# A change to a kernel

A Trainium2 kernel in Tile. Each change is traced through the code before it is run; then its result is given, and at the end why.

## The inputs

From the reference program:

~~~python
D_MODEL = 1024
BATCH = 1
SEQ = 256
DEPTH = 2
HEAD_DIM = 64
N_MOBA_HEADS = 8
N_FOX_HEADS = 8
N_ATTN_HEADS = N_MOBA_HEADS + N_FOX_HEADS
ATTN_WIDTH = N_ATTN_HEADS * HEAD_DIM
ROPE_DIMS = HEAD_DIM // 4
ROPE_THETA = 500000.0
MOBA_BLOCK = 256
MOBA_TOPK = 3
MOBA_QCHUNK = 64
FOX_QBLOCK = 128
FOX_BIAS_MEAN = 2.0
D_RNN = 1280
N_RNN_BLOCKS = 10
RNN_BLOCK_W = D_RNN // N_RNN_BLOCKS
CONV_WIDTH = 4
RG_C = 8.0
D_FF = 2816
N_EXPERTS = 8
TOP_K = 2
D_EXPERT = 3584
MOE_BLOCK = 256
N_EVEN_LAYERS = (DEPTH + 1) // 2
N_ODD_LAYERS = DEPTH // 2
NORM_EPS = 1e-6
kernel_name = "hybrid_moba_fox_rglru_moe"
~~~

The reference program's inputs, by name, type and shape:

~~~text
x: float32 [1, 256, 1024]
c: float32 [1, 1024]
w_ada: float32 [2, 1024, 6144]
b_ada: float32 [2, 6144]
norm_g: float32 [2, 4, 1024]
attn_w_in: float32 [1, 1024, 3080]
fox_b_f: float32 [1, 8]
attn_w_out: float32 [1, 1024, 1024]
ffn_w_gate: float32 [1, 1024, 2816]
ffn_w_up: float32 [1, 1024, 2816]
ffn_w_down: float32 [1, 2816, 1024]
lru_w_in: float32 [1, 1024, 2560]
lru_conv_w: float32 [1, 4, 1280]
lru_conv_b: float32 [1, 1280]
lru_w_a: float32 [1, 10, 128, 128]
lru_b_a: float32 [1, 1280]
lru_w_x: float32 [1, 10, 128, 128]
lru_b_x: float32 [1, 1280]
lru_lambda: float32 [1, 1280]
lru_w_out: float32 [1, 1280, 1024]
moe_w_router: float32 [1, 1024, 8]
moe_b_router: float32 [1, 8]
moe_w_gate: float32 [1, 8, 1024, 3584]
moe_w_up: float32 [1, 8, 1024, 3584]
moe_w_down: float32 [1, 8, 3584, 1024]
~~~

## The kernel

This version passes the check below. Parts that the changes do not touch are left out, as marked.

~~~python
from contextlib import ExitStack
import concourse.bass as bass
import concourse.tile as tile
from concourse.bass import ds
from concourse import mybir
from concourse._compat import with_exitstack
F32 = mybir.dt.float32
F32R = mybir.dt.float32r
BF16 = mybir.dt.bfloat16
U32 = mybir.dt.uint32
I32 = mybir.dt.int32
AF = mybir.ActivationFunctionType
ALU = mybir.AluOpType
AX = mybir.AxisListType
PSUM = bass.MemoryType.PSUM
P = 128
D = 1024
S = 256
KT = 8
EPS = 1e-6
NEG = -1.0e30
N_RNN = 10
N_EXP = 8
N_CH = 7
SUB = 1024
N_RAW = 6
N_SPLIT = 8
DENSE_AHEAD = 6
WARM = (14, 4, 2)
SM_SPEC = [
# ... lines 31 to 35 left out
SM = {}
# ... lines 37 to 40 left out
SM_COLS = _o
CAPS = [192, 128, 128, 64, 64, 64, 64]
def phases(chunks):
    out, prev = [], None
    for u, c in chunks:
        out += [(u, c, 0), (u, c, 1)]
        if prev:
            out.append((*prev, 2))
        prev = (u, c)
    return out + [(*prev, 2)]
def moe_phases():
    full = phases([(u, c) for u in (0, 2, 3) for c in range(N_CH)])
    full += [(1, c, w) for c in range(N_CH) for w in range(3)]
    narrow = phases([(u, c) for u in range(4, 8) for c in range(N_CH)])
    lead, b, n4 = 3 * N_CH + 3, 9 * N_CH, 3 * N_CH
    out, done = [], 0
    for i, ph in enumerate(full):
        out.append(ph)
        want = max(0, i + 1 - lead) * n4 // (b - lead) if i < b else n4 + (i + 1 - b) * 8 // 3
        out += narrow[done:want]
        done = max(done, want)
    return out + narrow[done:]
MOE_PHASES = moe_phases()
WIDE_FROM = MOE_PHASES.index((1, 0, 0))
def dense_plan():
    def ada(layer, s):
        return [("ada", layer, s, j) for j in range(KT)]
    def mix(main, fill):
        out, nf = [], len(fill) // 2
        nm = len(main) // 2
        done = 0
        for i in range(nm):
            out += main[2 * i:2 * i + 2]
            want = min(nf, -(-(i + 1) * nf * 6 // (nm * 5)))
            while done < want:
                out += fill[2 * done:2 * done + 2]
                done += 1
        return out + fill[2 * done:]
    plan = []
    for i in range(4):
        plan += [("ada", 0, w, 2 * i + j) for w in (1, 0) for j in range(2)]
        plan += [("v", h, i) for h in range(2)]
    att = []
    for h in range(8):
        att += [("q", h), ("k", h)]
    att += [("wo", p, "raw") for p in range(8)]
    late = ada(0, 2) + ada(0, 4) + ada(0, 3) + ada(0, 5)
    plan += att[:8] + mix(att[8:16], late[:8]) + mix(att[16:], late[8:])
    ffn = []
    for c in range(6):
        n = 4 if c < 5 else 2
        ffn += [("fg", 4 * c + j) for j in range(n)]
        ffn += [("fu", 4 * c + j) for j in range(n)]
        ffn += [("fd", 4 * c + j) for j in range(n)]
    plan += mix(ffn, ada(1, 1) + ada(1, 0) + ada(1, 2) + ada(1, 4) + ada(1, 3))
    lru = []
    for n in range(10):
        if n in (2, 6):
            lru.append(("ax", n // 4))
        lru.append(("lu", n))
    lru += [("ax", 2)] + [("lg", n) for n in range(10)] + [("lo", n) for n in range(10)]
    a5 = ada(1, 5)
    plan += lru[:20] + a5[:2] + lru[20:24] + a5[2:4] + lru[24:28]
    plan += a5[4:6] + lru[28:30] + a5[6:] + lru[30:] + [("pad",)]
    assert len(plan) % 2 == 0
    return plan
@with_exitstack
def trunk_kernel(ctx, tc, xin, cbc, sm_d, at_d, wd, wm, out, stage=9):
    nc = tc.nc
    ctx.enter_context(tc.manual_schedule())
    V, A, T, G, SY = nc.vector, nc.scalar, nc.tensor, nc.gpsimd, nc.sync
    const = ctx.enter_context(tc.tile_pool(name="const", bufs=1))
    raws = ctx.enter_context(tc.tile_pool(name="raws", bufs=N_RAW))
    hl = ctx.enter_context(tc.tile_pool(name="hl", bufs=1))
    tmp = ctx.enter_context(tc.tile_pool(name="tmp", bufs=2))
    ps = ctx.enter_context(tc.tile_pool(name="ps", bufs=1, space=PSUM))
    def bank(tag, bufs=1, dt=F32, shape=(P, 512)):
        return ps.tile(list(shape), dt, name=tag, tag=tag, bufs=bufs)
    def wbank():
        return bank("B", 4)
    x = const.tile([P, 2, D], F32, name="x")
    sm = const.tile([P, SM_COLS], F32, name="sm")
    pd = ExitStack()
    poolD = pd.enter_context(tc.tile_pool(name="poolD", bufs=1))
    cond = poolD.tile([P, D], F32, name="cond")
    modc = const.tile([P, 96], F32, name="modc")
    mhalf = const.tile([P, 2], F32, name="mhalf")
    G.memset(mhalf, -0.5)
    def C(name):
        o, w = SM[name]
        return sm[:, o:o + w]
    ident = C("ident")
    class Stream:
        def __init__(s, pages, kinds):
            s.pages, s.kinds = pages, kinds
            s.dma_at = 0
            s.at = 0
            s.raw = {}
            s.ready = []
            s.live = 0
            s.spare, s.cap, s.act = [], DENSE_AHEAD, True
            s.free, s.used, s.split = list(range(N_SPLIT)), [], 0
        def load(s):
            while s.dma_at < len(s.pages):
                if s.live < N_RAW:
                    make = None
                    tiles = [raws.tile([P, 2 * SUB], F32, name="raw")]
# ... lines 148 to 191 left out
        def over(s, page):
            make = s.raw[page][0]
            if make is None:
                s.live -= 1
            elif 2 * page + 2 < make[1]:
                s.spare.append(make)
            elif len(make) > 2:
                make[3].append(make[2])
        def pair(s, i, dt=F32, names=("raw", "raw")):
            return [hl.tile([P, SUB], dt, name=n, tag=f"{t}{i}") for n, t in zip(names, ("whi", "wlo"))]
        def lend_pair(s, last, then=None):
            i = s.free.pop()
            s.spare.append((lambda: s.pair(i), last, i, s.free if then is None else then))
        def release(s, n):
            for i, page in s.used[:n]:
                if i is not None:
                    s.free.append(i)
                    s.split -= 1
                if page is not None:
                    s.over(page)
            del s.used[:n]
        def fill(s, cap=None, ada=2):
# ... lines 214 to 228 left out
            s.load()
        def next(s, want=None):
            while not s.ready:
                s.step()
            w = s.ready.pop(0)
            assert want is None or w[2][0] == want, (w[2], want)
            return w
        def done(s, n=1, ada=2):
            s.release(n)
            s.fill(ada=ada)
# ... lines 239 to 244 left out
    def ranked(r, i):
        def get():
            if r not in regs:
                regs[r] = SY.value_load(regs["perm"][0:1, r:r + 1], min_val=0, max_val=N_EXP - 1)
            return wm[ds(regs[r], 1), i]
        return get
# ... lines 251 to 257 left out
    def mods(layer, which):
        o = layer * 48 + which * 8
        return modc[:, o:o + 8], C("ada_b")[:, o:o + 8]
    def norm_g(layer, i):
        o = (layer * 4 + i) * 8
        return C("norm_g")[:, o:o + 8]
    def pre_mod(layer, sc, sh, gi, ab=None, c=slice(0, 8)):
        a, b = ab or [const.tile([P, 8], F32, name=n, bufs=1) for n in ("modA", "modB")]
        m, bias = mods(layer, sc)
        V.scalar_tensor_tensor(a[:, c], m[:, c], 1.0, bias[:, c], op0=ALU.add, op1=ALU.add)
        V.tensor_tensor(a[:, c], a[:, c], norm_g(layer, gi)[:, c], op=ALU.mult)
        m, bias = mods(layer, sh)
        V.tensor_tensor(b[:, c], m[:, c], bias[:, c], op=ALU.add)
        return a, b
    rows = {}
    gcol = {}
    def gate_cols(layer, which, gi):
        g = gcol["g"] = tmp.tile([P, 8], F32, name="gcol", bufs=1)
        m, bias = mods(layer, which)
        V.tensor_tensor(g, m, bias, op=ALU.add)
        V.tensor_tensor(g, g, norm_g(layer, gi), op=ALU.mult)
    def gate_steps(pool, tag):
        g = gcol["g"]
        grow = rows["g"] = pool.tile([P, D], F32, name="grow", tag=tag, bufs=1)
        for h in range(2):
            b = wbank()
            for k in range(4):
                T.matmul(b[:, k * P:(k + 1) * P], g[:, h * 4 + k:h * 4 + k + 1].to_broadcast([P, P]),
                         ident, start=True, stop=True)
                yield
            A.activation(grow[:, h * 512:(h + 1) * 512], b, AF.Copy)
    def gate_rows():
        for _ in gate_steps(const, "grow"):
            pass
    def rstd(parts):
        v = tmp.tile([P, 1], F32, name="var", bufs=4)
        V.scalar_tensor_tensor(v, parts[:, 0:1], EPS, parts[:, 1:2], op0=ALU.add, op1=ALU.add)
        r = tmp.tile([P, 1], F32, name="rstd", bufs=4)
        G.tensor_tensor(r, v, mhalf[:, 0:1], op=ALU.pow)
        return r
    def sumsq(src_halves):
        parts = tmp.tile([P, 2], F32, name="parts", bufs=4)
        for h in range(2):
            sq = tmp.tile([P, 512], BF16, name="sq", bufs=1)
            A.activation(sq, src_halves[h], AF.Square, scale=1.0 / 32, accum_out=parts[:, h:h + 1])
        return parts
    def new_xs():
        return const.tile([P, 2, D], F32, name="xs", tag="xs", bufs=1)
    def pre_norm(tt, xs):
        r = rstd(sumsq([x[:, tt, :512], x[:, tt, 512:]]))
        for h in range(2):
            c = slice(h * 512, (h + 1) * 512)
            V.tensor_scalar(xs[:, tt, c], x[:, tt, c], r, None, op0=ALU.mult)
        return r
    def post_norm(tt, y):
        r = rstd(sumsq(y))
        yg = tmp.tile([P, D], F32, name="yg", bufs=1)
        for h in range(2):
            V.tensor_tensor(yg[:, h * 512:(h + 1) * 512], y[h], rows["g"][:, h * 512:(h + 1) * 512],
                            op=ALU.mult)
        for h in range(2):
            c = slice(h * 512, (h + 1) * 512)
            V.scalar_tensor_tensor(x[:, tt, c], yg[:, c], r, x[:, tt, c], op0=ALU.mult, op1=ALU.add)
    def transposes(xs, tt, banks):
        for k in range(KT):
            T.transpose(banks[k // 2][:, (k % 2) * 256 + tt * P:(k % 2) * 256 + (tt + 1) * P],
                        xs[:, tt, k * P:(k + 1) * P], ident)
    def split(hi, lo, v32, act=False):
        if act:
            A.activation(hi, v32, AF.Copy)
        else:
            V.tensor_copy(hi, v32)
        V.tensor_tensor(lo, v32, hi.bitcast(F32), op=ALU.subtract)
    def new_hT():
        return [const.tile([P, KT, S], F32R, name=n, tag=n, bufs=1) for n in ("hThi", "hTlo")]
    def make_hT(banks, a, b, pool, hT, ks=range(KT), act=False):
        for k in ks:
            v32 = pool.tile([P, S], F32, name="v32", bufs=2)
            A.activation(v32, banks[k // 2][:, (k % 2) * 256:(k % 2) * 256 + 256], AF.Identity,
                         scale=a[:, k:k + 1], bias=b[:, k:k + 1])
            split(hT[0][:, k], hT[1][:, k], v32, act)
        return hT
    def mm3(o, lh, ll, rh, rl, start, stop):
        T.matmul(o, lh, rh, start=start, stop=False)
        T.matmul(o, lh, rl, start=False, stop=False)
        T.matmul(o, ll, rh, start=False, stop=stop)
    def wstat(o, w, hi, lo):
        wh, wl = w[:2]
        for k in range(KT):
            c = slice(k * P, (k + 1) * P)
            mm3(o, wh[:, c], wl[:, c], hi[:, k], lo[:, k], k == 0, k == KT - 1)
    def y_banks():
        return [[bank("y0"), bank("y1")], [bank("t", 2), bank("t", 2)]]
    def down(Y, tt, yh, yl, w, start, stop):
        for h in range(2):
            c = slice(h * 512, (h + 1) * 512)
            mm3(Y[tt][h], yh, yl, w[0][:, c], w[1][:, c], start, stop)
    def warm(b, w, n):
        for _ in range(n):
            T.matmul(b, w[:, :P], w[:, :512], start=True, stop=True)
    def finish(Y, last, nxt, bridge=None):
        for tt in range(2):
            for h in range(2):
                c = slice(h * 512, (h + 1) * 512)
                for i, (w, yh, yl, st) in enumerate(last):
                    mm3(Y[tt][h], yh(tt), yl(tt), w[0][:, c], w[1][:, c], st, i == len(last) - 1)
        for tt in range(2):
            post_norm(tt, Y[tt])
        if not nxt:
            return None, None
        rs = []
        xs, banks = new_xs(), [wbank() for _ in range(4)]
        warm(banks[3], *(bridge or (last[-1][0][0], WARM[0])))
        for tt in range(2):
            rs.append(pre_norm(tt, xs))
            transposes(xs, tt, banks)
        return banks, rs
    def store():
        SY.dma_start(out.rearrange("(t p) d -> p t d", p=P), x)
    pa = ExitStack()
    poolA = pa.enter_context(tc.tile_pool(name="poolA", bufs=1))
    qk, qk32 = {}, {}
    for j in range(8):
        for kind in "qk":
            qk[kind, j] = poolA.tile([P, S], F32, name=f"{kind}{j}")
    v32 = poolA.tile([P, 2, D], F32, name="vall")
    idsel = poolA.tile([P, 8], F32, name="idsel")
    c8 = poolA.tile([P, S], F32, name="c8")
    pb = ExitStack()
    poolH = pb.enter_context(tc.tile_pool(name="poolH", bufs=1))
    at = poolH.tile([P, 640], F32, name="at")
# ... lines 389 to 396 left out
    for tt in range(2):
# ... lines 398 to 403 left out
        for _ in range(4):
# ... lines 405 to 424 left out
        for tt in range(2):
# ... lines 426 to 430 left out
    wf_hi = poolH.tile([P, KT, 72], F32R, name="wf_hi")
    wf_lo = poolH.tile([P, KT, 72], F32R, name="wf_lo")
# ... lines 433 to 438 left out
    def rope(kind, j):
        q32 = qk32.pop((kind, j))
        rb = wbank()
        T.matmul(rb[:, :S], rot, q32, start=True, stop=True)
        t2 = poolH.tile([P, S], F32, name="rt2", bufs=2)
        V.tensor_tensor(t2, rb[:, :S], sinT, op=ALU.mult)
        G.tensor_tensor(q32, q32, cosT, op=ALU.mult)
        V.tensor_tensor(qk[kind, j], t2, q32, op=ALU.add)
    s8 = const.tile([P, N_RNN], F32, name="s8")
    s4 = const.tile([P, N_RNN], F32, name="s4")
    def forget():
# ... lines 450 to 452 left out
        z, za, ones8 = [poolH.tile([72, S], F32, name=n) for n in ("fz", "fza", "ones8")]
        e1, e2, e3, msk = [poolH.tile([P, N_RNN], F32, name=n) for n in ("e1", "e2", "e3", "msk")]
# ... lines 455 to 461 left out
        A.activation(e1, e1, AF.Exp, scale=-1.0)
        A.activation(za, za, AF.Exp, scale=-1.0)
        V.tensor_scalar(e2, e1, 1.0, None, op0=ALU.add)
        A.activation(za, za, AF.Ln, bias=1.0)
        A.activation(s8, e2, AF.Ln)
        yield
        V.scalar_tensor_tensor(z, z, 0.0, za, op0=ALU.min, op1=ALU.subtract)
        V.tensor_scalar(e2, e2, -1.0, None, op0=ALU.add)
        V.tensor_scalar(z, z, -8.0, None, op0=ALU.mult)
        V.tensor_scalar(msk, e2, 0.0, None, op0=ALU.is_equal)
        V.tensor_tensor_scan(c8[:72], ones8, z, 0.0, op0=ALU.mult, op1=ALU.add)
        V.tensor_tensor(e3, e2, msk, op=ALU.add)
        yield
        V.reciprocal(e3, e3)
        V.tensor_tensor(s8, s8, e1, op=ALU.mult)
        V.tensor_tensor(s8, s8, e3, op=ALU.mult)
        V.tensor_tensor(e1, e1, msk, op=ALU.mult)
        V.tensor_tensor(s8, s8, e1, op=ALU.add)
        yield
        V.tensor_scalar(e2, lam, -1.0, 0.0, op0=ALU.mult, op1=ALU.max)
        V.tensor_tensor(s8, s8, e2, op=ALU.add)
        V.tensor_scalar(s4, s8, 4.0, None, op0=ALU.mult)
        V.tensor_scalar(s8, s8, -8.0, None, op0=ALU.mult)
        yield
    ADA_QK = [0, 0, 1, 1, 1, 0, 1, 1, 1, 2, 2, 1, 1, 1, 1, 1]
    ADA_SCORE = [2, 0, 1, 1, 2, 2, 3, 1, 3, 1]
    ADA_OUT = [0, 2, 1, 1, 1, 2, 0, 2, 0, 1]
    pend, fox = None, forget()
    for i in range(16):
# ... lines 491 to 494 left out
        if j < 4:
            qk32[kind, j] = poolH.tile([P, S], F32, name="qk32", tag="v32", bufs=2)
# ... lines 497 to 507 left out
    poolB = pb.enter_context(tc.tile_pool(name="poolB", bufs=1))
    mask = C("mask")
    pt4 = const.tile([P, 4, 384], F32, name="pt4", tag="hThi", bufs=1)
    def scores(p):
        q, k = qk["q", p], qk["k", p]
        mx = poolB.tile([P, 4], F32, name="mx", bufs=2)
        pr2 = poolB.tile([P, 2, 384], F32, name="pr", bufs=3)
        res = [pr2[:, hh] for hh in range(2)]
        sb = [wbank() for _ in range(2)]
        for tt in range(2):
# ... lines 518 to 532 left out
    def exps(res, mx):
        sums = poolB.tile([P, 4], F32, name="sums", bufs=2)
        for hh in range(2):
            for tt in range(2):
                c = slice(0, P) if tt == 0 else slice(P, 384)
                j = hh * 2 + tt
                A.activation(res[hh][:, c], res[hh][:, c], AF.Exp, scale=0.125, bias=mx[:, j:j + 1],
                             accum_out=sums[:, j:j + 1])
        return sums
    def norms(sums):
        dg = poolB.tile([P, 4, P], F32, name="dg", bufs=2)
        for j in range(4):
            G.tensor_scalar(dg[:, j], ident, sums[:, j:j + 1], None, op0=ALU.mult)
        return dg
    def turn(p, res, dg):
        for hh in range(2):
            pr = res[hh]
            b = wbank()
            T.matmul(b[:, 0:P], pr[:, P:2 * P], dg[:, 2 * hh + 1], start=True, stop=True)
            T.matmul(b[:, P:2 * P], pr[:, 0:P], dg[:, 2 * hh], start=True, stop=True)
            T.matmul(b[:, 2 * P:3 * P], pr[:, 2 * P:3 * P], dg[:, 2 * hh + 1], start=True, stop=True)
            A.activation(pt4[:, 2 * (p % 2) + hh], b[:, :384], AF.Copy)
    def heads_out(p):
        b = wbank()
        for kt in range(2):
            n = 256 - kt * P
            for hh in range(2):
                c = p * P + hh * 64
                T.matmul(b[hh * 64:hh * 64 + 64, :n], v32[:, kt, c:c + 64],
                         pt4[:, 2 * (p % 2) + hh, kt * 256:kt * 256 + n], start=kt == 0, stop=kt == 1)
        o = poolB.tile([P, S], F32, name="o", bufs=3)
        A.activation(o, b[:, :S], AF.Copy)
        return o
    def out_proj(p, o, w, end):
        for tt in range(2):
            for h in range(2):
                T.matmul(Y[tt][h], o_of(o)(tt), w[3][:, h * 512:h * 512 + 512], start=p == 0, stop=end)
    Y = y_banks()
    def o_of(t):
        return lambda tt: t[:, (1 - tt) * P:(2 - tt) * P]
# ... lines 573 to 597 left out
    banks, _ = finish(Y, [], stage > 1, (w[3], 4))
# ... lines 599 to 605 left out
    poolH = pa.enter_context(tc.tile_pool(name="poolF", bufs=1))
# ... lines 607 to 609 left out
    Y = y_banks()
    for c in range(6):
# ... lines 612 to 618 left out
        for j in range(n):
            w = ws.next("fu")
            wstat(bs[j][:, S:], w, hi, lo)
            sg = poolH.tile([P, S], F32, name="sg", bufs=2)
            A.activation(sg, bs[j][:, :S], AF.Silu)
            a32 = poolH.tile([P, S], F32, name="a32", bufs=2)
            V.tensor_tensor(a32, sg, bs[j][:, S:], op=ALU.mult)
            ah = poolH.tile([P, S], F32R, name="ah", bufs=5)
            al = poolH.tile([P, S], F32R, name="al", bufs=5)
# ... lines 628 to 630 left out
        def part(t):
            return lambda tt: t[:, tt * P:(tt + 1) * P]
# ... lines 633 to 653 left out
    def lend(make, last):
        ws.spare.append((make, len(plan) + 2 * last))
    def spare(tag, w=2 * SUB, pool=None, bufs=1):
        return (pool or poolM).tile([P, w], F32, name="raw", tag=tag, bufs=bufs)
    pa = ExitStack()
    poolR = pa.enter_context(tc.tile_pool(name="poolR", bufs=1))
    conv = poolR.tile([P, N_RNN, S], F32, name="conv")
    rg, aa = [[poolR.tile([P, 5, S], F32, name=f"{t}{g}", tag=f"{t}{g}") for g in range(2)]
# ... lines 662 to 664 left out
    ge = poolR.tile([P, N_RNN, S], F32, name="ge")
    cw, cb_ = C("conv_w"), C("conv_b")
    axw = []
    def conv_step(n, b):
        u = b[:, :S]
        cv = conv[:, n]
        A.activation(cv, u, AF.Identity, scale=cw[:, 30 + n:31 + n], bias=cb_[:, n:n + 1])
        for j in (2, 1, 0):
            sft = 3 - j
            V.scalar_tensor_tensor(cv[:, sft:], u[:, :S - sft], cw[:, j * 10 + n:j * 10 + n + 1], cv[:, sft:],
                                   op0=ALU.mult, op1=ALU.add)
    chl = {}
    def conv_split(n):
        ch = poolR.tile([P, S], F32R, name="ch", bufs=2)
        cl = poolR.tile([P, S], F32R, name="cl", bufs=2)
        split(ch, cl, conv[:, n], True)
        chl[n] = ch, cl
    def gates_mm(n):
        w = axw[n // 4]
        b = wbank()
        ch, cl = chl.pop(n)
        for g in range(2):
            c = slice((n % 4) * 256 + g * P, (n % 4) * 256 + g * P + P)
            mm3(b[:, g * S:(g + 1) * S], w[0][:, c], w[1][:, c], ch, cl, True, True)
        return b
    def gates_act(n, b):
        A.activation(rg[n // 5][:, n % 5], b[:, :S], AF.Sigmoid, bias=C("rb_a")[:, n:n + 1])
        ig = poolR.tile([P, S], F32, name="ig", bufs=2)
        A.activation(ig, b[:, S:], AF.Sigmoid, bias=C("rb_x")[:, n:n + 1])
        V.tensor_tensor(conv[:, n], conv[:, n], ig, op=ALU.mult)
        if n in (3, 7, 9):
            ws.done()
    ys = {}
    def recur(g):
        r, a_, c = rg[g], aa[g], conv[:, 5 * g:5 * g + 5]
        A.activation(r, r, AF.Sqrt)
        V.scalar_tensor_tensor(r, a_, 1.0, r, op0=ALU.add, op1=ALU.mult)
        V.tensor_tensor(r, r, c, op=ALU.mult)
        V.memset(a_[:, :, 0:1], 0.0)
        V.tensor_tensor_scan(*[t.rearrange("p n s -> p (n s)") for t in (c, a_, r)], 0.0,
                             op0=ALU.mult, op1=ALU.add)
    def gated(a, z):
        g = a // 5
        if a % 5 == 0:
            ys[g] = [poolR.tile([P, 5, S], F32R, name="y", tag=f"{t}{g}") for t in ("rg", "aa")]
        V.tensor_tensor(conv[:, a:z], conv[:, a:z], ge[:, a:z], op=ALU.mult)
        split(*[t[:, a - 5 * g:z - 5 * g] for t in ys[g]], conv[:, a:z], True)
    def exp_tanh(f, dst, scale, g):
        for i in range(5):
            n = 5 * g + i
            A.activation(dst[g][:, i], rg[g][:, i], f, scale=scale[:, n:n + 1])
    def gelu(n):
        A.activation(ge[:, n:n + 2], gbk.pop(n).rearrange("p (a b) -> p a b", a=2), AF.Gelu_apprx_tanh)
# ... lines 718 to 761 left out
        for _ in range(2):
            ws.lend_pair(len(plan) + 2 * 30)
    gated(8, 10)
    Y = y_banks()
# ... lines 766 to 770 left out
        def part(t):
            return lambda tt: t[:, tt * P:(tt + 1) * P]
# ... lines 773 to 783 left out
    def router(tt, banks):
        t = slice(tt * P, (tt + 1) * P)
        if not tt:
            rsb["h"] = poolR.tile([P, KT, S], F32, name="h32", tag="ge")
# ... lines 788 to 799 left out
        for tt in range(2):
# ... lines 801 to 809 left out
    poolM = pa.enter_context(tc.tile_pool(name="poolM", bufs=1))
    xsp = [poolM.tile([P, 2, D], F32R, name=n, tag=n) for n in ("xhi", "xlo")]
# ... lines 812 to 817 left out
    p1 = poolM.tile([P, 2, 8], F32, name="p1")
    wt = poolM.tile([P, 2, 8], F32, name="wt")
    iota, iota8 = C("iota"), C("iota8")
    lT = poolM.tile([8, S], F32, name="lT", tag="PT", bufs=4)
    A.activation(lT, lb[:8, 256:], AF.Copy)
    for tt in range(2):
        T.matmul(lb[:, tt * 8:tt * 8 + 8], lT[:, tt * P:(tt + 1) * P], ident[:8, :8], start=True, stop=True)
    def tokens_lo(tt):
        V.scalar_tensor_tensor(xsp[1][:, tt], x[:, tt], rx[tt], xsp[0][:, tt].bitcast(F32),
                               op0=ALU.mult, op1=ALU.subtract)
    for tt in range(2):
        A.activation(xsp[0][:, tt], x[:, tt], AF.Copy, scale=rx[tt])
    lg = poolM.tile([P, 2, 8], F32, name="lg")
    m8 = poolM.tile([P, 2, 8], F32, name="m8")
    ix = poolM.tile([P, 2, 8], U32, name="ix")
    ixf = poolM.tile([P, 2, 8], F32, name="ixf")
    g2 = poolM.tile([P, 2, 2], F32, name="g2")
    oh0 = poolM.tile([P, 2, 8], F32, name="oh0")
    sel = poolM.tile([P, 2, 8], BF16, name="sel")
    utri = poolM.tile([P, P], BF16, name="utri")
    one = poolM.tile([P, 1], BF16, name="one")
# ... lines 839 to 843 left out
    for tt in range(2):
        V.max(m8[:, tt], lg[:, tt])
    for tt in range(2):
# ... lines 847 to 851 left out
    V.tensor_tensor(sel, oh0, wt, op=ALU.add)
# ... lines 853 to 863 left out
    def column(t, e):
        return lambda tt: t[:, tt, e:e + 1]
    rest = []
    def extra():
        if not rest:
            rest.append(poolM.tile([P, SUB], F32, name="extra", tag="half"))
        return rest[0]
    def gather(items, cols, units, new_bank=lambda: bank("t", 2), taken={}):
        pp = poolM.tile([P, 2, 256], F32R, name="pp", tag="pp", bufs=1)
        o = 0
        offs = []
        for col, n, base in items:
            offs.append(o)
            V.scalar_tensor_tensor(pp[:, :, o:o + n], iota[:, :n].unsqueeze(1).to_broadcast([P, 2, n]),
                                   float(base), col(slice(0, 2)).to_broadcast([P, 2, n]), op0=ALU.add,
                                   op1=ALU.is_equal)
            o += n
        assert o == 256
        res, spans = [], []
        xr = None
        for i in cols:
            n = items[i][1]
            if n == 64:
                if xr is None:
                    w = sum(items[j][1] for j in cols if items[j][1] == 64)
                    if w == 256:
                        xr = const.tile([P, KT, w], F32, name="xTc", tag="hTlo", bufs=1)
                    else:
                        xr = extra()[:, :512].rearrange("p (k s) -> p k s", k=KT)
                    spans.append((offs[i], w, None))
                at = offs[i] - spans[-1][0]
                res.append(xr[:, :, at:at + 64])
                continue
            if i in taken:
                x2 = [t.rearrange("p (k s) -> p k s", k=KT) for t in taken[i]]
            else:
                x2 = [poolM.tile([P, KT, P], F32R, name=m, bufs=2) for m in ("xTh", "xTl")]
            spans.append((offs[i], n, x2))
            res.append(x2)
        for i in range(3):
            yield
        for k in range(KT):
            if k % 2 == 0:
                b = new_bank()
            c = slice(k * P, (k + 1) * P)
            ob = b[:, (k % 2) * 256:(k % 2) * 256 + 256]
            for tt in range(2):
                T.matmul(ob, xsp[0][:, tt, c], pp[:, tt], start=tt == 0, stop=False)
                T.matmul(ob, xsp[1][:, tt, c], pp[:, tt], start=False, stop=tt == 1)
            if k % 2 == 0:
                continue
            kk = slice(k - 1, k + 1)
            v = poolM.tile([P, 2, S], F32, name="vg", tag="v32", bufs=1)
            for o, n, x2 in spans:
                for q in range(2):
                    j = k - 1 + q
                    A.activation(v[:, q, o:o + n] if x2 else xr[:, j], b[:, q * 256 + o:q * 256 + o + n], AF.Identity,
                                 scale=ma[:, j:j + 1], bias=mb[:, j:j + 1])
            for o, n, x2 in spans:
                if x2:
                    split(x2[0][:, kk], x2[1][:, kk], v[:, :, o:o + n], True)
            yield
            yield
        for r, u in zip(res, units):
            u.x.append(r)
    def halves(o, xs, w, n, start, stop):
        for t in range(2):
            T.matmul(o[64 * t:64 * t + 64], xs, w[:, t * n:t * n + n], start=start, stop=stop)
    hc4 = []
    def packed_hT():
        if not hc4:
            t = poolM.tile([P, 4, 256], F32, name="hTc")
            hc4.extend(t[:, i] for i in range(4))
        hc4.append(hc4.pop(0))
        return hc4[0]
    class Unit:
        def __init__(s, rank, weight, kind, base=0):
            s.rank, s.weight, s.kind, s.base = rank, weight, kind, base
            s.wide, s.packed = kind == "A", kind == "C"
            s.packs = [False, True] if s.wide else [s.packed]
            s.tiles = len(s.packs)
            s.pt, s.x, s.sums, s.yc = [], [], None, None
        def maps(s):
            for i in range(s.tiles):
                m = poolM.tile([P, 2, S], F32, name="map", tag="v32", bufs=1)[:, :, :P]
                for tt in range(2):
                    o, src = m[:, tt], iota
                    if s.packs[i]:
                        o = o.rearrange("p (a b) -> p a b", a=2)
                        src = iota[:, :64].unsqueeze(1).to_broadcast([P, 2, 64])
                    if s.sums:
                        V.tensor_scalar(o, src, s.rank(tt), s.weight(tt), op0=ALU.is_equal, op1=ALU.mult)
                    else:
                        V.tensor_scalar(o, src, float(s.base + i * P), s.rank(tt), op0=ALU.add,
                                        op1=ALU.is_equal)
                for _ in range(4):
                    yield
                b = bank("t", 2)
                for tt in range(2):
                    T.transpose(b[:, tt * P:(tt + 1) * P], m[:, tt], ident)
                pt = poolM.tile([P, S], F32, name="PT", bufs=4)
                A.activation(pt, b[:, :S], AF.Copy)
                s.pt.append(pt)
                yield
        def proj(s, ws_, banks_, kind, beside):
            def piece(t, w, i):
                for kk in range(2):
                    k = 2 * i + kk
                    c = slice(kk * 512, kk * 512 + 512)
                    if s.packs[t]:
                        o = banks_[t][:, :256] if kind == "g" else banks_[t][:, 256:]
                        halves(o, s.x[t][:, k], w[3][:, c], 256, k == 0, k == KT - 1)
                    else:
                        xh, xl = s.x[t]
                        mm3(banks_[t], xh[:, k], xl[:, k], w[0][:, c], w[1][:, c], k == 0, k == KT - 1)
            ww = [ws_.next(kind) for _ in range(4)] if s.wide else [None] * 4
            if s.wide:
                for i in range(4):
                    piece(1, ww[i], i)
            for i in range(4):
                piece(0, ww[i] or ws_.next(kind), i)
                beside(i)
                ws_.done()
        def act_gate(s, gb):
            if s.packs[0]:
                return [None]
            g = poolM.tile([P, 512], F32, name="sg", bufs=2)
            A.activation(g, gb[0], AF.Silu)
            return [g, None][:s.tiles]
        def act_up(s, g, ub):
            for t in range(s.tiles):
                if s.packs[t]:
                    g[t] = poolM.tile([P, 512], F32, name="sg", bufs=2)
                    A.activation(g[t], ub[t], AF.Copy)
                else:
                    V.tensor_tensor(g[t], g[t], ub[t], op=ALU.mult)
            return g
        def turn(s, a):
            res = []
            for t in range(s.tiles):
                if t:
                    yield None
                b = bank("t", 2)
                for j in range(4):
                    T.transpose(b[:, j * P:(j + 1) * P], a[t][:, j * P:(j + 1) * P], ident)
                if s.packs[t]:
                    v = poolM.tile([P, 2, S], F32, name="v32", bufs=1)[:, 0]
                    A.activation(v, b[:, :256], AF.Silu)
                    hc = packed_hT()
                    V.tensor_tensor(hc, v, b[:, 256:], op=ALU.mult)
                    res.append(hc)
                else:
                    hh = poolM.tile([P, 512], F32R, name="hTh", bufs=2)
                    hlo = poolM.tile([P, 512], F32R, name="hTl", bufs=2)
                    A.activation(hh, b, AF.Copy)
                    V.tensor_tensor(hlo, b, hh.bitcast(F32), op=ALU.subtract)
                    res.append((hh, hlo))
            yield res
        def down(s, ws_, hT, c, beside, end):
            def piece(yb, w, t, j, first, last):
                if s.packs[t]:
                    m = (0, 2, 1, 3)[j]
                    halves(yb[0], hT[t][:, m * 64:m * 64 + 64], w[3], 512, first, last)
                    return
                for h in range(2):
                    q = slice(h * 512, h * 512 + 512)
                    hh, hlo = hT[t]
                    sl = slice(j * P, (j + 1) * P)
                    mm3(yb[h], hh[:, sl], hlo[:, sl], w[0][:, q], w[1][:, q], first, last)
            if s.yc:
                b = wbank()
                for j in range(4):
                    piece([b], ws_.next("d"), 0, j, j == 0, j == 3)
                    if j == 3:
                        if c == 0:
                            V.tensor_copy(s.yc[0], b)
                        else:
                            V.tensor_tensor(s.yc[0], s.yc[0], b, op=ALU.add)
                        end()
                    beside(j)
                    ws_.done()
                return
            if not s.wide:
                if c == 0:
                    s.yb = [bank("y0")] if s.packed else [bank("y0"), bank("y1")]
                for j in range(4):
                    w = ws_.next("d")
                    piece(s.yb, w, 0, j, c == 0 and j == 0, c == N_CH - 1 and j == 3)
                    if j == 3:
                        end()
                    beside(j)
                    ws_.done()
                return
            if c == 0:
                s.ya = [poolM.tile([P, D], F32, name="ya", tag="xhi"), extra()[:, 512:]]
            ww = [ws_.next("d") for _ in range(4)]
            for t in (1, 0):
                yb = [bank("y1")] if t else [wbank(), wbank()]
                for j in range(4):
                    piece(yb, ww[j], t, j, j == 0, j == 3)
                    if not t and j < 3:
                        beside(j)
                        ws_.done()
                for h, b in enumerate(yb):
                    o = s.ya[t][:, h * 512:h * 512 + 512]
                    if c == 0:
                        V.tensor_copy(o, b)
                    else:
                        V.tensor_tensor(o, o, b, op=ALU.add)
            end()
            beside(3)
            ws_.done()
    class Moe:
        def __init__(s, stream, first):
            s.ws, s.first, s.late, s.tasks = stream, first, [], []
            s.gate, s.up, s.turns, s.hT = {}, {}, [], {}
        def tick(s):
            for q in (s.late, s.tasks):
                while q:
                    try:
                        next(q[0])
                        return
                    except StopIteration:
                        q.pop(0)
        def drain(s, q):
            while q:
                for _ in q.pop(0):
                    pass
        def phase(s, u, c, w, ph_last=False):
            def beside(i):
                if i == 0 and w == 1:
                    s.gate[u] = u.act_gate(s.gate[u])
                for t in s.turns[:]:
                    if t[2] or i == 3 or (ph_last and i):
                        s.turn(t)
                s.tick()
                if i == 3 and w == 1:
                    s.turns.append([u, c, False, u.turn(u.act_up(s.gate.pop(u), ub))])
            if w == 2 and (u, c) not in s.hT:
                s.finish_turn(u, c)
            if w == 0:
                if c == 0 and len(u.x) < u.tiles:
                    s.drain(s.tasks)
                s.gate[u] = s.up[u] = [wbank() for _ in range(u.tiles)]
                u.proj(s.ws, s.gate[u], "g", beside)
            elif w == 1:
                ub = [b if p else wbank() for b, p in zip(s.up.pop(u), u.packs)]
                u.proj(s.ws, ub, "u", beside)
            else:
                s.down(u, c, s.hT.pop((u, c)), beside)
        def turn(s, t):
            t[2] = True
            h = next(t[3])
            if h:
                s.hT[t[0], t[1]] = h
                s.turns.remove(t)
        def finish_turn(s, u, c):
            for t in s.turns[:]:
                while t in s.turns and t[:2] == [u, c]:
                    s.turn(t)
        def down(s, u, c, hT, beside):
            if c == 0 and not u.wide and not u.yc:
                s.drain(s.late)
            def end():
                if c == N_CH - 1:
                    if len(u.pt) < u.tiles:
                        s.drain(s.tasks)
                    s.drain(s.late)
                    s.late.append(s.scatter(u))
                    s.tick()
            u.down(s.ws, hT, c, beside, end)
        def scatter(s, u):
            if u.wide or u.yc:
                y = u.ya if u.wide else u.yc
            else:
                y = tmp.tile([P, D], F32, name="ysb", tag="yg", bufs=1)
                for h, b in enumerate(u.yb):
                    A.activation(y[:, h * 512:(h + 1) * 512], b, AF.Copy)
                y = [y]
            for _ in range(3):
                yield
            if s.first:
                total["acc"] = const.tile([P, 2, D], F32, name="acc", tag="xs", bufs=1)
            acc = total["acc"]
            for tt in range(2):
                for h in range(2):
                    q = slice(h * 512, h * 512 + 512)
                    b = u.sums[tt][h] if u.sums else bank("t", 2)
                    for t in range(u.tiles):
                        pt = u.pt[t][:, tt * P:(tt + 1) * P]
                        if u.packs[t]:
                            r = slice(64 * h, 64 * h + 64)
                            pt, yq = pt[r], y[t][r, :512]
                        else:
                            yq = y[t][:, q]
                        T.matmul(b, pt, yq, start=t == 0 and not u.sums, stop=t == u.tiles - 1)
                    if u.sums:
                        pass
                    elif s.first:
                        V.tensor_scalar(acc[:, tt, q], b, u.weight(tt), None, op0=ALU.mult)
                    else:
                        V.scalar_tensor_tensor(acc[:, tt, q], b, u.weight(tt), acc[:, tt, q],
                                               op0=ALU.mult, op1=ALU.add)
                    yield h == 1
            s.first = False
        def finish(s, close):
            s.drain(s.tasks)
            for ready in s.late.pop(0):
                if ready:
                    next(close)
            s.drain([close])
    unit0 = Unit(column(p1, 0), column(wt, 0), "B")
    prep = gather([(column(p1, 0), P, 0), (column(p1, 1), P, 0)], [0], [unit0], wbank)
    next(prep)
    tokens_lo(1)
    ws.done(len(last))
    for _ in prep:
        pass
    cnts = poolM.tile([P, 8], F32, name="cnts")
    srt = poolM.tile([P, 8], F32, name="srt")
    perm = poolM.tile([P, 8], U32, name="perm")
    permf = poolM.tile([P, 8], F32, name="permf")
    permi = poolM.tile([P, 8], I32, name="permi")
    V.tensor_copy(cnts, rb[:, 16:24])
    over = poolM.tile([P, 1], F32, name="over")
    overi = poolM.tile([P, 1], I32, name="overi")
    ohr = poolM.tile([P, 7, 8], F32, name="ohr")
    pr = poolM.tile([P, 2, 7], F32, name="pr")
    wtr = poolM.tile([P, 2, 7], F32, name="wtr")
    jk = poolM.tile([P, 8], F32, name="jk")
    def ranks():
# ... lines 1195 to 1199 left out
        for tt in range(2):
            V.tensor_scalar(wt[:, tt], wt[:, tt], g2[:, tt, 1:2], None, op0=ALU.mult)
            V.scalar_tensor_tensor(wt[:, tt], oh0[:, tt], g2[:, tt, 0:1], wt[:, tt], op0=ALU.mult, op1=ALU.add)
        yield
        V.tensor_copy(srt[:, 7:8], cnts[:, 0:1])
        V.memset(cnts[:, 0:1], -1.0)
        V.max(ixf[:, 0], cnts)
        V.max_index(perm, ixf[:, 0], cnts)
        V.tensor_copy(srt[:, 0:7], ixf[:, 0, 0:7])
        yield
        V.tensor_copy(permf, perm)
        V.tensor_copy(permi, permf)
        regs["perm"] = permi
        yield
        V.tensor_tensor(srt, srt, C("caps"), op=ALU.subtract)
        V.tensor_reduce(over, srt, axis=AX.X, op=ALU.max)
        V.tensor_scalar(over, over, 0.0, None, op0=ALU.max)
        V.tensor_copy(overi, over)
        yield
        V.tensor_tensor(ohr, iota8.unsqueeze(1).to_broadcast([P, 7, 8]),
                        permf[:, 0:7].unsqueeze(2).to_broadcast([P, 7, 8]), op=ALU.is_equal)
        prod = poolM.tile([P, 512], F32, name="sg", bufs=2)[:, :112]
        prod = prod.rearrange("p (t r e) -> p t r e", t=2, r=7)
        for src, dst in ((p1, pr), (wt, wtr)):
            V.tensor_tensor(prod, src.unsqueeze(2).to_broadcast([P, 2, 7, 8]),
                            ohr.unsqueeze(1).to_broadcast([P, 2, 7, 8]), op=ALU.mult)
            V.tensor_reduce(dst, prod, axis=AX.X, op=ALU.add)
            yield
    total = {}
    moe = Moe(ws, True)
    units = [unit0] + [Unit(column(pr, r), column(wtr, r), "ABBCCCC"[r]) for r in range(7)]
    def quad():
        return [(column(pr, r), 64, 0) for r in range(3, 7)]
    def lend_lo():
        lend(lambda: [spare("xlo")], len(pages))
        yield
    def gather_pair():
        yield from gather(pair, [0, 1], units[2:4], taken={1: ws.pair(place[0], F32R, ("xTh", "xTl"))})
    pair = [(column(pr, r), P, 0) for r in (1, 2)]
    units[4].yc = [poolM.tile([P, 512], F32, name="yc")]
    both = [(column(pr, 0), n, b) for n, b in ((P, 0), (64, P), (64, P + 64))]
    plan = {
        (0, 0, 0): [ranks(), unit0.maps()],
        (0, 4, 0): [gather_pair()],
        (2, 2, 0): [units[2].maps()],
        (3, 2, 0): [units[3].maps()],
        (0, 6, 0): [gather(quad(), [0, 1, 2, 3], units[4:8])],
        (3, 5, 2): [gather(both, [0, 1], [units[1]] * 2), lend_lo()],
        (1, 5, 0): [units[1].maps()],
    }
    for r in range(4, 8):
        plan[r, 2, 0] = [units[r].maps()]
    def preload():
        for tt in range(2):
            for h, q in enumerate(cols):
                if tt and h:
                    yield
                b = units[7].sums[tt][h] = bank("y1") if tt and h else wbank()
                T.matmul(b, ident, total["acc"][:, tt, q], start=True, stop=False)
                yield
    cols = [slice(0, 512), slice(512, 1024)]
    units[7].sums = [[None] * 2 for _ in range(2)]
    plan[7, 5, 1] = [preload()]
    for at, ph in enumerate(MOE_PHASES):
        if ph == (7, 3, 0):
            gate_cols(1, 5, 3)
            moe.tasks.append(gate_steps(const, "hThi"))
            flag = nc.values_load(overi[0:1, 0:1], min_val=0, max_val=S)
        if ph == (1, 0, 0):
            ws.free.append(place.pop())
            lent = 0
        if at >= WIDE_FROM and lent < 4 and ws.free:
            ws.lend_pair(len(pages) * 2)
            lent += 1
        moe.tasks += plan.get(ph, [])
        ws.cap = 4 if at >= WIDE_FROM else N_SPLIT
        moe.phase(units[ph[0]], *ph[1:], ph == MOE_PHASES[-2])
    res = const.tile([P, 2, D], F32, name="res", tag="hTlo")
    def closing(y):
        rs = []
        for tt in range(2):
            parts = sumsq(y[tt])
            for h, q in enumerate(cols):
                V.tensor_tensor(res[:, tt, q], y[tt][h], rows["g"][:, q], op=ALU.mult)
            rs.append(rstd(parts))
            yield
        for tt in range(2):
            for q in cols:
                V.scalar_tensor_tensor(res[:, tt, q], res[:, tt, q], rs[tt], x[:, tt, q], op0=ALU.mult, op1=ALU.add)
                SY.dma_start(out[tt * P:(tt + 1) * P, q], res[:, tt, q])
    acc = total["acc"]
    moe.finish(closing(units[7].sums))
    for tt in range(2):
        for h, q in enumerate(cols):
            A.activation(acc[:, tt, q], units[7].sums[tt][h], AF.Copy)
    with tc.If(flag > 0):
        capv = poolM.tile([P, 8], F32, name="capv")
        ctr = poolM.tile([P, 1], F32, name="ctr")
        tt8 = poolM.tile([P, 8], F32, name="tt8")
        V.tensor_scalar(capv, iota8, 0.0, float(P), op0=ALU.is_equal, op1=ALU.mult)
# ... lines 1300 to 1302 left out
        for tt in range(2):
            V.tensor_tensor(p1[:, tt], p1[:, tt], capv, op=ALU.subtract)
        V.memset(ctr, 0.0)
        ro = poolM.tile([P, 2, 2], F32, name="ro")
        zero = poolM.tile([P, 2, 1], F32, name="zero")
        V.memset(zero, 0.0)
        xsp[:] = [poolM.tile([P, 2, D], F32R, name=n, tag=n) for n in ("xhi", "xlo")]
        for tt in range(2):
            r = rstd(sumsq([x[:, tt, :512], x[:, tt, 512:]]))
            for h in range(2):
                q = slice(h * 512, (h + 1) * 512)
                z = poolM.tile([P, 512], F32, name="sg", bufs=2)
                V.tensor_scalar(z, x[:, tt, q], r, None, op0=ALU.mult)
                split(xsp[0][:, tt, q], xsp[1][:, tt, q], z, True)
        with tc.For_i(0, N_EXP) as e:
            V.tensor_scalar(tt8, iota8, ctr, None, op0=ALU.is_equal)
# ... lines 1319 to 1350 left out
    def ks(w, j):
        return w[:, j * P:(j + 1) * P].reshape(KT, P, P).transpose(1, 0, 2).reshape(P, SUB)
    def rows(w, j):
        return w[j * P:(j + 1) * P]
# ... lines 1355 to 1393 left out
    def cols(a):
        a = np.asarray(a)
        return a.reshape(-1, P).T
    sm = np.zeros((P, SM_COLS), f)
    def put(name, v):
        o, w = SM[name]
        sm[:v.shape[0], o:o + w] = v
# ... lines 1401 to 1422 left out
    at = np.zeros((P, 640), f)
# ... lines 1424 to 1450 left out
_INS = ["x", "c", "sm", "at", "wd", "wm"]
def kernel(**inputs):
# ... lines 1453 to 1458 left out
    for name in _INS:
        a = laid[name]
        arrays[f"in_{name}_dram"] = a
        args.append(nc.dram_tensor(f"in_{name}_dram", a.shape, mybir.dt.from_np(a.dtype),
                                   kind="ExternalInput").ap())
    args.append(nc.dram_tensor("out_0_dram", (S, D), F32, kind="ExternalOutput").ap())
# ... lines 1465 to 1469 left out
~~~

## The check

Each version is built for the chip and then run in the instruction-level simulator with its race detector on. The run must end, and the outputs must be finite and agree with the reference within bounds. A version can fail by a data race, a semaphore race, a deadlock, NaN or inf, wrong values, a read of memory that it has not written, or a refusal by the build. The simulator fills memory that was never written with NaN and refuses most reads of bytes that still belong to an earlier tile. Tile gives a tile its slot at its first write; tiles of one tag take their slots in the order in which the code first writes them, while other ready work may be reordered; a deadlock over slots is found when the kernel is built.

## Change 1, to the kernel above

~~~diff
--- before.py
+++ after.py
@@ -62,6 +62,7 @@
     return out + narrow[done:]
 MOE_PHASES = moe_phases()
 WIDE_FROM = MOE_PHASES.index((1, 0, 0))
+WIDE_LAST = MOE_PHASES.index((1, N_CH - 1, 2))
 def dense_plan():
     def ada(layer, s):
         return [("ada", layer, s, j) for j in range(KT)]
@@ -945,7 +946,7 @@
             s.pt, s.x, s.sums, s.yc = [], [], None, None
         def maps(s):
             for i in range(s.tiles):
-                m = poolM.tile([P, 2, S], F32, name="map", tag="v32", bufs=1)[:, :, :P]
+                m = poolM.tile([P, 2, P], F32, name="map", bufs=1)
                 for tt in range(2):
                     o, src = m[:, tt], iota
                     if s.packs[i]:
@@ -961,7 +962,7 @@
                 b = bank("t", 2)
                 for tt in range(2):
                     T.transpose(b[:, tt * P:(tt + 1) * P], m[:, tt], ident)
-                pt = poolM.tile([P, S], F32, name="PT", bufs=4)
+                pt = poolM.tile([P, S], F32 if s.sums else F32R, name="PT", bufs=4)
                 A.activation(pt, b[:, :S], AF.Copy)
                 s.pt.append(pt)
                 yield
@@ -1089,16 +1090,19 @@
             while q:
                 for _ in q.pop(0):
                     pass
-        def phase(s, u, c, w, ph_last=False):
+        def phase(s, u, c, w, ph_last=False, alone=False):
+            free = alone or not u.packed
             def beside(i):
                 if i == 0 and w == 1:
                     s.gate[u] = u.act_gate(s.gate[u])
                 for t in s.turns[:]:
-                    if t[2] or i == 3 or (ph_last and i):
-                        s.turn(t)
-                s.tick()
+                    if (i == 3 and (free or not t[0].packed)) or (ph_last and i):
+                        while t in s.turns:
+                            s.turn(t)
+                if free:
+                    s.tick()
                 if i == 3 and w == 1:
-                    s.turns.append([u, c, False, u.turn(u.act_up(s.gate.pop(u), ub))])
+                    s.turns.append([u, c, u.turn(u.act_up(s.gate.pop(u), ub))])
             if w == 2 and (u, c) not in s.hT:
                 s.finish_turn(u, c)
             if w == 0:
@@ -1112,8 +1116,7 @@
             else:
                 s.down(u, c, s.hT.pop((u, c)), beside)
         def turn(s, t):
-            t[2] = True
-            h = next(t[3])
+            h = next(t[2])
             if h:
                 s.hT[t[0], t[1]] = h
                 s.turns.remove(t)
@@ -1133,39 +1136,45 @@
                     s.tick()
             u.down(s.ws, hT, c, beside, end)
         def scatter(s, u):
-            if u.wide or u.yc:
-                y = u.ya if u.wide else u.yc
+            if u.sums:
+                y = tmp.tile([P, D], F32, name="ysb", tag="yg", bufs=1)
+                A.activation(y[:, :512], u.yb[0], AF.Copy)
+                for _ in range(3):
+                    yield
+                for tt in range(2):
+                    for h in range(2):
+                        r = slice(64 * h, 64 * h + 64)
+                        T.matmul(u.sums[tt][h], u.pt[0][r, tt * P:(tt + 1) * P], y[r, :512], start=False, stop=True)
+                        yield h == 1
+                return
+            if u.wide:
+                ys = [[u.ya[0][:, :512], u.ya[0][:, 512:]], [u.ya[1]]]
             else:
-                y = tmp.tile([P, D], F32, name="ysb", tag="yg", bufs=1)
-                for h, b in enumerate(u.yb):
-                    A.activation(y[:, h * 512:(h + 1) * 512], b, AF.Copy)
-                y = [y]
-            for _ in range(3):
-                yield
+                ys = [u.yc or u.yb]
             if s.first:
                 total["acc"] = const.tile([P, 2, D], F32, name="acc", tag="xs", bufs=1)
-            acc = total["acc"]
-            for tt in range(2):
-                for h in range(2):
-                    q = slice(h * 512, h * 512 + 512)
-                    b = u.sums[tt][h] if u.sums else bank("t", 2)
-                    for t in range(u.tiles):
-                        pt = u.pt[t][:, tt * P:(tt + 1) * P]
-                        if u.packs[t]:
-                            r = slice(64 * h, 64 * h + 64)
-                            pt, yq = pt[r], y[t][r, :512]
-                        else:
-                            yq = y[t][:, q]
-                        T.matmul(b, pt, yq, start=t == 0 and not u.sums, stop=t == u.tiles - 1)
-                    if u.sums:
-                        pass
-                    elif s.first:
-                        V.tensor_scalar(acc[:, tt, q], b, u.weight(tt), None, op0=ALU.mult)
-                    else:
-                        V.scalar_tensor_tensor(acc[:, tt, q], b, u.weight(tt), acc[:, tt, q],
-                                               op0=ALU.mult, op1=ALU.add)
-                    yield h == 1
+            acc, first = total["acc"], s.first
             s.first = False
+            for t, parts in enumerate(ys):
+                for i, src in enumerate(parts):
+                    yr = tmp.tile([P, 2, 512], F32R, name="yr", tag="yg", bufs=1)
+                    split(yr[:, 0], yr[:, 1], src, True)
+                    yield
+                    yield
+                    whole = len(parts) == 2
+                    for h in (i,) if whole else range(2):
+                        q = slice(h * 512, h * 512 + 512)
+                        r = slice(None) if whole else slice(64 * h, 64 * h + 64)
+                        for tt in range(2):
+                            b = bank("t", 2)
+                            for j in range(2):
+                                T.matmul(b, u.pt[t][r, tt * P:(tt + 1) * P], yr[r, j], start=j == 0, stop=j == 1)
+                            if first:
+                                V.tensor_scalar(acc[:, tt, q], b, u.weight(tt), None, op0=ALU.mult)
+                            else:
+                                V.scalar_tensor_tensor(acc[:, tt, q], b, u.weight(tt), acc[:, tt, q],
+                                                       op0=ALU.mult, op1=ALU.add)
+                            yield
         def finish(s, close):
             s.drain(s.tasks)
             for ready in s.late.pop(0):
@@ -1244,7 +1253,7 @@
         (2, 2, 0): [units[2].maps()],
         (3, 2, 0): [units[3].maps()],
         (0, 6, 0): [gather(quad(), [0, 1, 2, 3], units[4:8])],
-        (3, 5, 2): [gather(both, [0, 1], [units[1]] * 2), lend_lo()],
+        (3, 3, 2): [gather(both, [0, 1], [units[1]] * 2), lend_lo()],
         (1, 5, 0): [units[1].maps()],
     }
     for r in range(4, 8):
@@ -1273,7 +1282,7 @@
             lent += 1
         moe.tasks += plan.get(ph, [])
         ws.cap = 4 if at >= WIDE_FROM else N_SPLIT
-        moe.phase(units[ph[0]], *ph[1:], ph == MOE_PHASES[-2])
+        moe.phase(units[ph[0]], *ph[1:], ph == MOE_PHASES[-2], at > WIDE_LAST)
     res = const.tile([P, 2, D], F32, name="res", tag="hTlo")
     def closing(y):
         rs = []
~~~

### Trace

1. Hunks in order.
- `WIDE_LAST`: index of `(1, 6, 2)`.
- `maps`: `m` leaves tag `v32` for its own tag `map`, `[P, 2, P]`, 1 slot, 1 KiB per partition.
- `pt`: F32R unless `s.sums`; still tag `PT`, 4 slots.
- `phase`: packed units neither tick nor turn packed tiles unless `alone`; turns run to their end at `i == 3`.
- `turn`: the list loses its flag, and the generator is now `t[2]`.
- `scatter`: an own path for `sums`; otherwise `yr` (`[P, 2, 512]` F32R, tag `yg`) holds hi/lo, with two matmuls per `t` bank.
- Gather for unit 1 moves from `(3, 5, 2)` to `(3, 3, 2)`; the call passes `at > WIDE_LAST`.

2. Phase order. `full` has 63 entries before the 21 wide ones. After wide phase j, narrow indices below 21 + (j+1)*8//3 are out: 23, 26, 29, 31 ... 71 (j=18), 74 (j=19), 77 (j=20). Narrow chunk n has its phases at 3n-1, 3n, 3n+1. Groups are at most three long, and ten narrow phases, 74 to 83, follow `WIDE_LAST`.

3. `map` slot: could two maps be live? `tasks` is a FIFO, so one `maps` generator ends before the next begins, and tile 0's transposes precede tile 1's first write. One slot suffices. The slice `m[:, tt]` is `[P, 128]`, as `iota` was used before. The growth is 1 KiB; the pool total cannot be formed from the printed lines.

4. Does `s.sums` hold when `maps` runs? Generators start lazily, and `units[7].sums = [[None] * 2 ...]` is set before the loop. The list is non-empty, so unit 7 takes the weighted F32 map and the others 0/1 maps. 0 and 1 survive F32R rounding. Matmul dtypes pair: `pt` F32R with `yr` F32R; unit 7 has F32 with F32 `y`.

5. `sg` has two slots. Can a deferred narrow turn hold one too long? Narrow `(n, 1)` takes one in `act_up`. A wide `w == 1` takes one in `act_gate` at i=0 (now two), and its second in `act_up` at i=3, which comes after the turns loop in the same `beside`; by then the narrow one has been transposed. Two narrow tiles pending would need indices 3n and 3n+3 in one group, which is four long. Conversely the wide pair is turned at i=3 of the following narrow phase, since `not t[0].packed`, before that phase's `act_up`. The order of those lines closes it.

6. Is `hT` ready for `w == 2`? The wide turn runs both yields through `while t in s.turns`. A narrow turn not yet made goes through `finish_turn`, which now calls `next(t[2])`. For the last chunk, `(7, 5, 2)` is `ph_last` and turns `(7, 6)` at i=1.

7. Unit 1's gather. `(3, 3, 2)` is full index 55, `(1, 0, 0)` is 63. It yields 11 times: phases 55 to 57 at four ticks, well before 63. Its `xTh` tile is the third gather tile on two slots; unit 0's is long finished. It is the last reader of `xsp`, and `lend_lo` queues behind it, so lending `xlo` early follows its readers. `extra()` has tag `half`; whether lines 812 to 817 lend that tag as a raw page is left out, so nothing rests on it.

8. Unit 3's late scatter and bank `y1`. At `c == 0` `Moe.down` drains `late` only for a unit neither wide nor with `yc`, and the wide down writes `y1` at j=2. Scatter(3) starts in `end()` at index 62: tick 1 splits `y0`, `beside(3)` gives tick 2. Narrow 20 gives none. Phase j=0 gives ticks 3 to 6, and tick 5 splits `y1`. So `y1` is read two phases before the wide write.

9. Scatter values. B: `parts` is `[y0, y1]`, `whole`, part i goes to half i. Packed: one part, rows 0-63 for h=0 and 64-127 for h=1. Wide: `ya[0]` in two 512-column parts with `pt[0]`, then `ya[1]` with `pt[1]`. `first` is saved before `s.first = False`, and unit 0 writes all four `(tt, q)` pieces with `tensor_scalar`; none is accumulated unwritten.

10. Engine rules. `split` reads `y0` by ACT, then by V with one PSUM and one SBUF input; both write SBUF. `lo` depends on `hi`, which orders the two bank readers. The Trainium skill's "PSUM — Partial Sum Buffer" allows one PSUM tensor input for VectorE, and this has one. Row halves go to separate `t` tiles, each with `start` at j=0, so no two row tiles share one tile. `yr` is 4 KiB, the size of `ysb`.

11. `PT` slots. Unit 6's is written near j=12 and freed by the drain at narrow 67. Unit 1's tiles: `maps` starts at j=15; tick 5 falls at j=16, tick 10 at j=18, because scatter(6) takes j=17. Unit 7's map gets two ticks at j=18 and three at j=19, so its tile is written at j=19. At most three of these are live together, under four.

12. `B` banks around `gate_steps`, which holds one across yields. It is appended at narrow 71 and first ticks at j=20. Live then: two wide down banks plus its own, three. Scatter(1) yields 14 times: one in `end()`, one in `beside(3)`, twelve in 74 to 76. Gate steps resume at 77 with their own bank plus `(7, 5)`'s. At 78, tick 1 is the last matmul; tick 2 copies the bank out and starts `preload`. By tick 4 three `sums` banks plus `(7, 5)`'s make four. At 80, `(7, 6, 0)` reuses the slot freed by `act_up`. No fifth holder appears.

13. Does `preload` read a finished `acc`? Scatter(1)'s 14th yield comes in phase 76 after the last `acc` update, and `late` is served first. Its fourth bank `y1`, in 79, was last read by the wide down.

14. `finish`: the `sums` scatter yields three `None`, then False, True, False, True. Two ticks are spent in `end()` and `beside(3)`; both True values remain for `next(close)`, each after both halves of its `tt`. `closing` therefore reads complete sums.

15. Weighing. No printed line yields a fault. The riskiest new access is the delayed read of `y1` by scatter(3) before the wide down rewrites it, closed by the four ticks of `(1, 0, 0)`. What stays open is the extra 1 KiB and the unseen lending of `half`. The forecast is that this version passes.

Verdict before the run: it passes the check (chance of passing: 77 in 100).

### Result

The version passed the check. It also gave the right result on a Trainium2 chip.

## Why change 1 passed

A near version deadlocked:

~~~text
DeadlockException: Deadlock detected!
Tile v32_10503 (needed by I-10504, InstActivation from kernel.py::1012) is waiting for a slot of tag 'v32' (without tag= or offset=, a tile's tag is its name) of pool 'poolM' (bufs=1); all of that tag's slots are held by map_10459.
Tile raw_10561 (needed by I-10563, InstDMACopy from kernel.py::163) is waiting for a slot of tag 'whi3' of pool 'hl' (bufs=1); all of that tag's slots are held by raw_10374.
If the tiles on a line above must be live at the same time, raise bufs= for their tag or give some of them another tag.
  line 1474, in kernel: with tile.TileContext(nc) as tc:
~~~

From that version to this one:

~~~diff
--- before.py
+++ after.py
@@ -947,5 +947,5 @@
         def maps(s):
             for i in range(s.tiles):
-                m = poolM.tile([P, 2, S], F32, name="map", tag="v32", bufs=1)[:, :, :P]
+                m = poolM.tile([P, 2, P], F32, name="map", bufs=1)
                 for tt in range(2):
                     o, src = m[:, tt], iota
~~~

In the near version `map` and the packed turn's `v = poolM.tile([P, 2, S], F32, name="v32", bufs=1)` share the single `v32` slot. `maps` writes its tile, runs `for _ in range(4): yield`, and issues the transposes that release it only on the fifth tick. This change gates ticks with `if free:` and defers packed turns to `i == 3` of a free phase.

Traced for unit 6: (6,2,0), (6,2,1) and (6,1,2) follow wide phase (1,3,1). The map is written at `i == 0` of (1,3,2). The deferred turn of (6,2) writes `v32` at `i == 3` there, before that tick. The map's transposes are issued only in (1,4,0). ACT then waits at the Silu for a release that is later in the code, while TensorE must first pass the down phase (6,2,2), whose matmuls read the `hT` made from that Silu's `v32` tile.

The message shows this pattern: `v32_10503`, needed by an `InstActivation`, waits while `map_10459` holds the slot, and a page DMA waits for `whi3`. Which unit 10459 belongs to, and that `whi3` hangs behind ACT, is likely, not printed.

`m = poolM.tile([P, 2, P], F32, name="map", bufs=1)` gives the map its own slot, so the turn no longer waits for it. The deciding rule, one slot held until its last reader, comes from the message and the stated slot behaviour.

The trace in hindsight. The forecast was right, but the main risk was not examined. Step 3 tests map against map ("One slot suffices") and never the old sharing with the turn's `v32`; step 15 names `y1` instead as riskiest.

Step 2 is false in "Narrow chunk n has its phases at 3n-1, 3n, 3n+1": index 3n+1 is the down phase of chunk n-1; chunk n's own down is at 3n+4 (chunk 27, the last, at 83). The later steps do not use the wrong value. The counts of ticks, banks and `PT` tiles in steps 8 and 11 to 14 recount correctly.

The pass settles, for this build, the 1 KiB growth left open in step 3 and the early lending and `half` doubt in step 7, which rested on left-out lines.

To carry over. When a change moves the ticks or turns of interleaved generators, list every tile of each one-slot tag and check whether another generator writes that tag between a tile's first write and the yield that issues its last reader.
